# A change to a kernel

A Trainium2 kernel in raw Bass. Each change is traced through the code before it is run; then its result is given, and at the end why.

## The inputs

From the reference program:

~~~python
D_MODEL = 2048
BATCH = 1
SEQ = 512
DEPTH = 2
DEC_BATCH = 8
DEC_SEQ = 1
PAST_LEN = 512
PAGE_SIZE = 128
N_A = DEPTH // 2
N_B = DEPTH - N_A
D_POOL = D_MODEL
POOL_WINDOWS = (2, 4, 8, 16)
N_POOL_GROUPS = len(POOL_WINDOWS)
POOL_GROUP = D_POOL // N_POOL_GROUPS
POOL_BUF = max(POOL_WINDOWS) - 1
HEAD_DIM = 128
N_HEADS = D_MODEL // HEAD_DIM
N_KV = 4
GROUP_REP = N_HEADS // N_KV
D_ATT = N_HEADS * HEAD_DIM
D_KV = N_KV * HEAD_DIM
N_BRANCH = 3
CMP_LEN = 32
CMP_STRIDE = 16
SLC_BLOCK = 64
N_SEL = 8
WINDOW = 512
N_BUCKETS = 32
MAX_DISTANCE = 128
Q_BLOCK = 32
RMS_EPS = 1e-6
SCALE = HEAD_DIM ** -0.5
NEG_INF = -1e30
FORCE_SCORE = 1e9
kernel_name = 'yoco_pool_nsa_decode_step'
~~~

The reference program's inputs, by name, type and shape:

~~~text
x_prompt: float32 [1, 512, 2048]
x_sample: float32 [8, 1, 2048]
state_pool: float32 [1, 8, 15, 2048]
cache_k_cmp: float32 [40, 128, 4, 128]
cache_v_cmp: float32 [40, 128, 4, 128]
cache_k_slc: float32 [40, 128, 4, 128]
cache_v_slc: float32 [40, 128, 4, 128]
state_k_win: float32 [8, 512, 4, 128]
state_v_win: float32 [8, 512, 4, 128]
page_table: int32 [8, 4]
c_prompt: float32 [1, 2048]
c_sample: float32 [8, 2048]
g_norm: float32 [2, 2048]
w_ada: float32 [2, 2048, 6144]
b_ada: float32 [2, 6144]
w_in_a: float32 [1, 2048, 4096]
w_grp: float32 [1, 4, 512, 512]
pool_scale: float32 [1, 2048]
w_out_a: float32 [1, 2048, 2048]
g_kv: float32 [2048]
w_kv: float32 [2048, 3072]
pe_k: float32 [32, 128]
w_ck1: float32 [4096, 128]
w_ck2: float32 [128, 128]
pe_v: float32 [32, 128]
w_cv1: float32 [4096, 128]
w_cv2: float32 [128, 128]
rel_bias: float32 [32, 16]
w_in_b: float32 [1, 2048, 8240]
w_out_b: float32 [1, 2048, 2048]
g_final: float32 [2048]
~~~

## The kernel

This version passes the check below. Parts that the changes do not touch are left out, as marked.

~~~python
from contextlib import ExitStack
import numpy as np
import concourse.bass as bass
from concourse import mybir
F32 = mybir.dt.float32
F32R = mybir.dt.float32r
I32 = mybir.dt.int32
ALU = mybir.AluOpType
ACT = mybir.ActivationFunctionType
AX = mybir.AxisListType
P = 128
DM = 2048
KT = DM // P
TP, TS = 512, 8
T = TP + TS
HT = T // 2
NT = TP // P
ML = 48
NC = 9
NH, NKV, REP, HD = 16, 4, 4, 128
NBR = 3
PB = 15
WINDOWS = (2, 4, 8, 16)
NCMP = 31
CL, CS_ = 32, 16
NPG = 4
GLEN = 1025
SCALE = float(HD) ** -0.5
# ... lines 29 to 65 left out
def wait(eng, sem, value):
    if not (isinstance(value, int) and value <= 0):
        eng.wait_ge(sem, value)
class Own:
    def __init__(self, eng, sem):
        self.eng, self.sem, self.base, self.n = eng, sem, 0, 0
# ... lines 72 to 87 left out
        self.base, self.n = self.start + turns * self.per, 0
def looped(eng, own, turns, body, head=1, tail=0):
    for i in range(head):
        own.turn(i, body)
    if turns > head + tail:
        with eng.Fori(head, turns - tail) as i:
            own.turn(i, body)
    for i in range(turns - tail, turns):
        own.turn(i, body)
    own.ended(turns)
Q_ADA, Q_U, Q_Z, Q_MIX, Q_OA, Q_KV, Q_G, Q_H, Q_OB = 0, 48, 56, 64, 66, 74, 86, 87, 119
D_U, D_Z, D_MIX, D_OA, D_KV, D_G, D_H, D_OB = 0, 8, 16, 24, 32, 44, 45, 77
# ... lines 100 to 102 left out
def build(nc, ins, outs):
    A = ins
    (y_prompt, y_sample, pool_p, k_cmp_p, v_cmp_p, k_slc_p, v_slc_p, k_win_p, v_win_p,
     pool_s, k_cmp_s, v_cmp_s, k_slc_s, v_slc_s, k_win_s, v_win_s) = outs
    with ExitStack() as ctx:
        def sem(name):
            return ctx.enter_context(nc.semaphore(name))
        def dram(name, shape):
            return nc.dram_tensor(name, shape, F32, kind="Internal").ap()
        BASE = 16512
        cursor = [BASE]
        def place(name, shape, dt=F32):
            n = int(np.prod(shape[1:])) * 4
            t = nc.alloc_sbuf_tensor_at(name, list(shape), dt, offset=cursor[0])
            cursor[0] += (n + 31) // 32 * 32
            return t
# ... lines 119 to 121 left out
        CON = place("consts", [P, NCONST])
        MODT = place("modT", [P, 2 * ML, NC])
        AMOD = place("a_mod", [P, 2, KT, NC])
        VECT = place("vecT", [P, 80])
        PTAB = place("page_tab", [1, 32], I32)
        h_at = cursor[0]
        HH = place("h_hi", [P, KT, T], F32R)
        HL = place("h_lo", [P, KT, T], F32R)
        h_end = y_at = cursor[0]
# ... lines 131 to 133 left out
        c_at = cursor[0]
        END = 229368
        cursor[0] = h_at
# ... lines 137 to 144 left out
        cursor[0] = y_at
# ... lines 146 to 150 left out
        cursor[0] = c_at
        HI += [place(f"w_hi{i}", [P, 4, 256], F32R) for i in range(2, 4)]
        LO += [place(f"w_lo{i}", [P, 4, 256], F32R) for i in range(2, 4)]
        cursor[0] = c_at
# ... lines 155 to 162 left out
        cursor[0] = c_at
# ... lines 164 to 168 left out
        cursor[0] = c_at + 2 * 4 * T * 4
# ... lines 170 to 174 left out
        cursor[0] = c_at
        cursor[0] = c_at + 2 * T * 4
        RT = [place(f"resid_tmp{i}", [P, TS]) for i in range(2)]
        ZS = nc.alloc_sbuf_tensor_at("z_pool", [P, KT, T], F32, offset=x_at)
        cursor[0] = c_norm_end
# ... lines 180 to 182 left out
        KCS = place("kc_sample_T", [P, TS, NKV * NCMP])
# ... lines 184 to 186 left out
        cursor[0] = y_at
        KCF = place("k_cmp_T", [P, NKV, T])
        VCF = place("v_cmp_T", [P, NKV, T])
# ... lines 190 to 192 left out
        cursor[0] = h_at
        W1 = [place(f"w_c1_{i}", [P, CL, P]) for i in range(2)]
        PG = [place(f"pages{i}", [P, NPG, 512]) for i in range(2)]
# ... lines 196 to 198 left out
        cursor[0] = y_at + 2 * NKV * T * 4
        W2 = [place(f"w_c2_{i}", [P, P]) for i in range(2)]
        PE_ = [place(f"pe{i}", [CL, P]) for i in range(2)]
        PET = [place(f"pe_T{i}", [P, CL]) for i in range(2)]
        PEC = place("pe_term", [P, 2])
        VCP = place("vc_prompt", [NCMP, NKV, P])
        assert cursor[0] <= y_at + 3 * NKV * T * 4 + 0
        cursor[0] = x_at
        PR = place("probs", [P, 1280])
        PT = place("probs_T", [P, 1280])
        VG = place("v_group", [P, 2, NT, P])
        BH = place("bias_heads", [P, 2, 512])
        ZB = place("z_silu", [P, NBR, 2, T])
        TMP = place("o_times_z", [P, TP])
        assert cursor[0] <= c_at
        cursor[0] = c_at + TS * P * 4
        QS = place("q_heads", [P, 2, TP])
# ... lines 216 to 219 left out
        cursor[0] = keep_end
        SZD = place("z_silu_sample", [P, NBR, NH, TS])
        QD = place("q_sample", [P, NH, TS])
# ... lines 223 to 225 left out
        cursor[0] = h_at
        cursor[0] = h_at
# ... lines 228 to 231 left out
        PTN = place("probs_T_new", [1, 2, P])
# ... lines 233 to 237 left out
        BD = place("bias_sample", [P, 513])
        BCD = place("bias_cmp_sample", [P, NCMP])
        IMP = place("importance", [P, 9])
# ... lines 241 to 255 stand in the diff
        S = [bank(f"work{i}") for i in range(3)]
        O = bank("out_acc")
        g_scr = dram("g_scr", (NH, 2 * GLEN))
        b_scr = dram("b_scr", (NH, P, 512))
        c_scr = dram("c_scr", (NH, NCMP, TP))
# ... lines 261 to 266 stand in the diff
        hi_ready = sem("hi_ready")
# ... lines 268 to 270 left out
        acc_free = sem("acc_free")
# ... lines 272 to 294 left out
        hf_ready = sem("h_full_ready")
# ... lines 296 to 315 left out
        s_cw1 = sem("compress_weights_in")
        s_pt = sem("page_table_in")
        s_pe = sem("pe_turned")
        s_pee = sem("pe_copied")
        s_pg = [sem(f"pages_in{i}") for i in range(4)]
        ctr = sem("pages_turned")
        ctre = [sem(f"pages_turned_copied{i}") for i in range(2)]
        cw1 = sem("hidden_done")
# ... lines 324 to 334 left out
        a_done = sem("scores_done")
        negm = sem("max_ready")
        e_done = sem("exp_done")
        r_ready = sem("row_factor_ready")
# ... lines 339 to 348 stand in the diff
        sd_step = sem("sample_softmax_step")
        sd_exp = sem("sample_exp")
        sd_pe = sem("sample_pe_step")
        sd_ev = sem("sample_copied")
        s_vn = [sem(f"v_new_in{i}") for i in range(2)]
        pv = sem("sample_values_done")
        pve = sem("sample_values_copied")
        ydec = sem("y_sample_ready")
        ys_hi = sem("y_hi_ready")
# ... lines 358 to 365 stand in the diff
            return [ap[:, 0:HT], ap[:, HT:T]]
        def dyn(t, i, n=1):
            return t[:, bass.ds(i, n)] if not isinstance(i, int) else t[:, i:i + n]
        def flat(ap):
            return ap.rearrange("p a n -> p (a n)")
        def cols(w, j, at, n=256):
# ... lines 372 to 375 left out
        kv_out_s = [x[:, x.shape[1] - 1].rearrange("b g d -> b (g d)") for x in (k_cmp_s, v_cmp_s, k_slc_s, v_slc_s, k_win_s, v_win_s)]
        block = ctx.enter_context(nc.Block())
        @block.sync
        def _(sp):
# ... lines 380 to 402 left out
            quads(Q_KV, w_kv, 12)
# ... lines 404 to 411 stand in the diff
                wait(sp, free, value)
                for t in range(NPG):
                    sp.dma_start(PG[i][:, t, :], cache[bass.ds(page[t], 1)].rearrange("o t g d -> (o t) (g d)")).then_inc(s_pg[i], 16)
# ... lines 415 to 420 stand in the diff
                    for j in range(4):
                        load(Q_H + 4 * i + blk, j, cols(w_b, j, blk * DM + i * 256))
# ... lines 423 to 442 left out
            for br in range(2):
                def vals(i, br=br):
                    for s in range(4):
# ... lines 446 to 451 left out
                        else:
                            sp.wait_ge(pv, m - 3)
# ... lines 454 to 459 stand in the diff
            pool.dma_start(CON[:, :], A["consts"]).then_inc(s_con, 16)
            pool.dma_start(CROW[0:1, :], A["c_prompt"]).then_inc(s_rows, 16)
            pool.dma_start(CROW[1:NC, :], A["c_sample"]).then_inc(s_rows, 16)
# ... lines 463 to 528 left out
                pool.wait_ge(s_pooled, g + 1)
# ... lines 530 to 535 stand in the diff
                    pool.wait_ge(tm_ready, n + 1)
                    rows = P if t < NT else TS
                    dst = kv_out_p[i][t * P:(t + 1) * P] if t < NT else kv_out_s[i]
                    pool.dma_start(dst, TM[n % 4][0:rows, :]).then_inc(tm_out[n % 4], 16)
# ... lines 540 to 594 left out
            nc.gpsimd.memset(PX[:, :], 0.0)
# ... lines 596 to 607 stand in the diff
                        b = 4 * i + s
                        pool.wait_ge(dsc, 8 * br + b + 1)
                        q = QD[:, :, :].rearrange("p (g r) b -> p g b r", g=NKV)
                        mk = CON[:, bass.ds(b * 8 + C_MSK, 8)] if not isinstance(b, int) else CON[:, C_MSK + 8 * b:C_MSK + 8 * b + 8]
# ... lines 612 to 635 stand in the diff
        def _(act):
# ... lines 637 to 673 left out
            def rms(r):
                act.wait_ge(sq_used, KT * (r + 1))
                for half in range(2):
                    last = nc.scalar.activation(RMS[:, half * HT:(half + 1) * HT], S[half][:, 0:HT], ACT.Sqrt,
                                                scale=1.0 / DM, bias=CON[:, C_EPS:C_EPS + 1])
                last.then_inc(rms_ready, 1)
            def apply(a):
                l = (0, None, 1, None)[a]
                for k in range(KT + 1):
                    if k < KT:
# ... lines 684 to 689 stand in the diff
                            nc.scalar.activation(HF[k % 3][:, :], TN[k % 2][:, :], ACT.Copy, scale=vec(2, k)).then_inc(hf_ready, 1)
                        else:
                            nc.scalar.activation(HF[k % 3][:, 0:TP], TN[k % 2][:, 0:TP], ACT.Identity,
                                                 scale=AMOD[:, l, k, 0:1], bias=MODT[:, ML * l + k, 0:1]).then_inc(hf_ready, 1)
                    if k and a < 3:
                        act.wait_ge(hf_ready, KT * a + k)
# ... lines 696 to 701 stand in the diff
            rms(0)
            act.wait_ge(amod, 1)
            apply(0)
            def dense_tile(q, d, mm):
                if mm == 0:
                    act.wait_ge(first_done, d + 1)
                else:
                    act.wait_ge(w_used, 4 * q + 4)
# ... lines 710 to 764 left out
            for i, dst in enumerate((KCF, VCF, KS, VF, KW, VF)):
                if i == 5:
                    act.wait_ge(kv_tr, 20)
                def kv_pair(pp, i=i, dst=dst):
# ... lines 769 to 771 left out
                    for mm in range(2):
                        dense_tile(q, d, mm)
                        for half in range(2):
                            to = dyn(dst, 2 * pp + mm)[:, :, half * HT:(half + 1) * HT].rearrange("p o t -> p (o t)")
                            last = nc.scalar.activation(to, D[2 * mm + half][:, 0:HT], ACT.Copy)
                        last.then_inc(acc_free, 1)
                looped(act, o, 2, kv_pair)
            def hidden(n, kv, base):
                act.wait_ge(cw1, n + 1)
# ... lines 781 to 797 stand in the diff
            apply(2)
# ... lines 799 to 816 left out
            def turned(n, u):
                act.wait_ge(b_done, n + 1)
                wait(act, c_done, n)
# ... lines 820 to 869 stand in the diff
                nc.scalar.activation(src, src, ACT.Exp, bias=SST[:, n:n + 1], accum_out=SST[:, 4 + n:5 + n]).then_inc(sd_exp, 1)
            act.wait_ge(ydec, 1)
            for k in range(KT):
                y_hi(1, k)
# ... lines 874 to 879 stand in the diff
            V = nc.vector
# ... lines 881 to 927 left out
            def rstd(r):
# ... lines 929 to 934 stand in the diff
                        if a or k >= 2:
                            dve.wait_ge(hf_ready, KT * a + k - 1)
# ... lines 937 to 942 stand in the diff
            rstd(0)
# ... lines 944 to 1014 left out
            for i, src in enumerate((KCF, VCF, KS, VF, KW, VF)):
                los(Q_KV + 2 * i, 2)
                for t in range(5):
                    n = 5 * i + t
                    rows = P if t < NT else TS
# ... lines 1020 to 1022 left out
                    V.tensor_copy(TM[n % 4][0:rows, :], S[n % 2][0:rows, :]).then_inc(tm_ready, 1)
# ... lines 1024 to 1031 stand in the diff
                    dst = dyn(KCS, b).rearrange("p o n -> p (o n)")
                    V.tensor_copy(dst, O[:, 0:NKV * NCMP]).then_inc(cout, 1)
                else:
# ... lines 1035 to 1048 stand in the diff
            V.tensor_copy(flat(VCP[:, :, :]), O[0:NCMP, :]).then_inc(cout, 1)
            apply(2)
# ... lines 1051 to 1056 left out
            W_AT = [0, 1, 3, 6]
# ... lines 1058 to 1078 left out
            def factor(i, u):
# ... lines 1080 to 1084 left out
                at = 2 * i + (br * NH + hh)
                gate = GT[:, :, bass.ds(at, 1)] if not isinstance(at, int) else GT[:, :, at:at + 1]
                mul = V.tensor_tensor(STAT[:, 8:12], STAT[:, 8:12], gate.rearrange("p t o -> p (t o)"), ALU.mult)
                if u < 2:
# ... lines 1089 to 1094 stand in the diff
                dve.wait_ge(acc_free, 2 * (D_H + 4 * i + br + 1) + hh + 1)
                y = dyn(Y, 2 * i + hh)[:, :, 0:TP].rearrange("p o t -> p (o t)")
                if br == 0:
                    V.tensor_tensor(y, O[:, :], ZB[:, br, hh, 0:TP], ALU.mult).then_inc(o_used, 1)
# ... lines 1099 to 1102 left out
            def heads(i):
                for s in range(17):
                    if s < 16:
                        lo(Q_H + 4 * i + (s + 1) // 4, (s + 1) % 4)
# ... lines 1107 to 1117 stand in the diff
                    for s in range(2):
                        pages_out(16 + 8 * br + 2 * i + s, s)
                looped(dve, o, 4, keys)
            dve.wait_ge(sd_pe, 1)
            o(V.tensor_tensor(SC[:, :], D[3][:, 0:NCMP], BCD[:, :], ALU.add))
            o(V.tensor_reduce(SST[:, 0:1], SC[:, :], AX.X, ALU.max))
            V.tensor_scalar(SST[:, 0:1], SST[:, 0:1], -1.0, None, ALU.mult).then_inc(sd_step, 1)
# ... lines 1125 to 1165 left out
            for br in range(2):
                def vals(i, br=br):
                    for s in range(2):
                        b = 2 * i + s
                        m = 8 * br + b
                        dve.wait_ge(pv, m + 1)
                        V.tensor_copy(dyn(OD[1 + br], b).rearrange("p o h -> p (o h)"), S[s][:, 0:NH]).then_inc(pve, 1)
# ... lines 1173 to 1178 stand in the diff
                o(V.tensor_tensor(dst, OD[br][:, :, :].rearrange("p b h -> p h b"), SZD[:, br, :, :], ALU.mult))
# ... lines 1180 to 1186 left out
            dve.wait_ge(s_xb, 16)
# ... lines 1188 to 1201 stand in the diff
            mm_, tr = nc.tensor.matmul, nc.tensor.transpose
# ... lines 1203 to 1324 left out
            for i, src in enumerate((KCF, VCF, KS, VF, KW, VF)):
# ... lines 1326 to 1329 left out
                for t in range(5):
                    rows = P if t < NT else TS
# ... lines 1332 to 1334 left out
                    for g in range(NKV):
# ... lines 1336 to 1351 stand in the diff
                    for t in range(NPG):
                        last = tr(S[g % 2][:, P * t:P * t + P], PG[slot][:, t, P * g:P * g + P], ident)
                    last.then_inc(ctr, 1)
            def hidden(n, kv, src, peeled=False):
                wait(pe, csr, n)
                for l in range(CL):
                    at = [src[:, :, l:l + 16 * (NCMP - 1) + 1:16]]
                    last = mm_(S[2][:, 0:NKV * NCMP], W1[kv][:, l, :], at[0], start=(l == 0), stop=(l == CL - 1))
                last.then_inc(cw1, 1)
            def second(n, kv, prompt=False):
                pe.wait_ge(csr, n + 1)
                wait(pe, cout, n)
                if kv == 0:
                    last = mm_(O[:, 0:NKV * NCMP], W2[0][:, :], CSIL2[0][:, :], start=True, stop=True)
                elif not prompt:
                    last = mm_(O[0:NKV * NCMP, 0:P], CSIL2[1][:, :], W2[1][:, :], start=True, stop=True)
                else:
# ... lines 1369 to 1387 stand in the diff
                for kk in range(4):
                    last = products(D[0:2], j % 2, kk, 0, HH, HL, 4 * j + kk, j == 0 and kk == 0, j == 3 and kk == 3)
# ... lines 1390 to 1397 left out
            pe.wait_ge(gt_ready, 1)
# ... lines 1399 to 1408 stand in the diff
                    kc = KCP[:, bass.ds(at, NCMP)] if not isinstance(at, int) else KCP[:, at:at + NCMP]
# ... lines 1410 to 1420 left out
            W_AT = [0, 1, 3, 6]
            def turn(i, u):
# ... lines 1423 to 1427 left out
                else:
                    for b, at, j in ((0, 0, 0), (1, 0, 1), (1, 3, 3), (2, 0, 2)):
                        for t in range(j, NT):
                            c = (at + t - j) * P
                            src = (W_AT[t] + j) * P
                            last = tr(S[b][:, c:c + P], PR[:, src:src + P], ident)
                last.then_inc(b_done, 1)
# ... lines 1435 to 1440 stand in the diff
                else:
# ... lines 1442 to 1461 left out
            pe.wait_ge(acc_free, 2 * D_OB)
# ... lines 1463 to 1476 stand in the diff
                        pe.wait_ge(kst, m + 1)
                        for g in range(NKV):
# ... lines 1479 to 1481 left out
                            last = mm_(D[2][r, br:br + 1], q, KN[s % 2][:, g:g + 1], start=False, stop=False, skip_group_check=True)
# ... lines 1483 to 1489 stand in the diff
            pe.wait_ge(sd_ev, 1)
            tr(S[0][0:NKV * NCMP, 0:P], PX[:, :], ident).then_inc(sd_pe, 1)
            pe.wait_ge(sd_ev, 2)
            mm_(S[1][:, 0:9], PTC[:, :], CON[0:NKV * NCMP, C_OVL:C_OVL + 9], start=True, stop=True).then_inc(sd_pe, 1)
# ... lines 1494 to 1497 left out
            for br in range(2):
# ... lines 1499 to 1501 left out
                tr(S[2][0:1, P * br:P * br + P], SD[br][:, 512:513], ident).then_inc(sd_pe, 1)
            for b in range(TS):
                last = mm_(O[:, NH * b:NH * b + NH], VCS[:, b, :], PTG[:, :].rearrange("p (g n) -> p g n", g=NKV)[:, :, 4 * b:4 * b + 4],
                           start=True, stop=True)
# ... lines 1506 to 1538 stand in the diff
_OUTS = [(1, 512, 2048), (8, 1, 2048), (1, 1, 15, 2048)] + [(1, 512, 4, 128)] * 6 + \
    [(1, 8, 15, 2048)] + [(8, 1, 4, 128)] * 4 + [(8, 512, 4, 128)] * 2
def kernel(**inputs):
# ... lines 1542 to 1547 left out
    ins = {n: nc.dram_tensor(f"in_{n}", a.shape, mybir.dt.from_np(a.dtype), kind="ExternalInput").ap() for n, a in arrays.items()}
# ... lines 1549 to 1552 left out
~~~

## The check

Each version is built for the chip and then run in the instruction-level simulator with its race detector on. The run must end, and the outputs must be finite and agree with the reference within bounds. A version can fail by a data race, a semaphore race, a deadlock, NaN or inf, wrong values, a read of memory that it has not written, or a refusal by the build. The simulator fills memory that was never written with NaN and refuses most reads of bytes that still belong to an earlier tile.

## Change 1, to the kernel above

~~~diff
--- before.py
+++ after.py
@@ -241,15 +241,21 @@
         DRP = place("dropped", [P, 3, 7])
         GD = place("gates_sample", [P, NBR])
         SST = place("sample_stats", [P, 16])
-        VN = [place(f"v_new{i}", [1, 512]) for i in range(2)]
         OD = [place(f"o_sample{i}", [P, TS, NH]) for i in range(NBR)]
         OM = place("o_sample_tmp", [P, NH, TS])
         ZERO = place("zeros", [P, P])
         assert cursor[0] <= h_at + 2 * CL * P * 4, cursor[0] - h_at
         cursor[0] = x_at
         PG += [place(f"pages{i}", [P, NPG, 512]) for i in range(2, 4)]
+        VN = [place("v_new0", [1, TS * 512])]
+        assert cursor[0] <= c_at
+        cursor[0] = h_at + 2 * CL * P * 4 + 2 * NPG * 512 * 4
+        VN += [place("v_new1", [1, TS * 512])]
+        assert cursor[0] <= h_end
         cursor[0] = y_at
-        YN = [place(f"y_rows{i}", [P, DM]) for i in range(2)]
+        cursor[0] = h_at
+        YN = [place(f"y_rows{i}", [P, DM]) for i in range(5)]
+        assert cursor[0] <= h_end
         def bank(name):
             return ctx.enter_context(nc.psum_tensor(name, [P, 512], F32))
         D = [bank(f"acc{i}") for i in range(4)]
@@ -261,6 +267,8 @@
         x_scr = dram("x_scr", (P, KT * T))
         vc_scr = dram("vc_scr", (NCMP, NKV * P))
         gd_scr = dram("gd_scr", (NBR, P))
+        bd_scr = dram("bd_scr", (P, 513))
+        bcd_scr = dram("bcd_scr", (P, NCMP))
         ident = CON[:, C_ID:C_ID + P]
         ones = CON[:, C_ONE:C_ONE + P]
         raw_full = [sem(f"raw_full{i}") for i in range(8)]
@@ -339,10 +347,12 @@
         p_ready = sem("probs_ready")
         b_done = sem("probs_turned")
         pt_ready = sem("probs_T_ready")
+        pt2_ready = sem("probs_T_rest_ready")
         c_done = sem("values_done")
         o_used = sem("values_used")
         s_dm = sem("sample_consts_ready")
         s_bd = sem("sample_bias_in")
+        s_bds = sem("sample_bias_rows_out")
         qp_ready = sem("q_one_sample_ready")
         kst = sem("sample_keys_staged")
         dsc = sem("sample_scores_done")
@@ -358,8 +368,8 @@
         ys = sem("y_split")
         s_xb = sem("x_back")
         yn_tr = sem("y_turned")
-        yn_ready = sem("y_rows_ready")
-        yn_out = [sem(f"y_rows_out{i}") for i in range(2)]
+        yn_ready = [sem(f"y_rows_ready{i}") for i in range(2)]
+        yn_out = sem("y_rows_out")
         def vec(v, k):
             return VECT[:, v * KT + k:v * KT + k + 1]
         def halves(ap):
@@ -404,8 +414,6 @@
             for j in range(4):
                 load(Q_G, j, cols(w_b, j, 4 * DM, 48), 48)
             sp.wait_ge(w_used, 4 * Q_G)
-            for i, n in enumerate("kv"):
-                sp.dma_start(W1[i][:, :, :], A[f"w_c{n}1"].rearrange("(l p) n -> p l n", p=P)).then_inc(s_cw1, 16)
             sp.wait_ge(s_pt, 16)
             def page_loads(i, b, free, value, cache):
                 page = [sp.value_load(PTAB[0:1, bass.ds(b * NPG + t, 1)], min_val=0, max_val=cache.shape[0] - 1) for t in range(NPG)]
@@ -415,6 +423,9 @@
             def pages(b):
                 for kv, cache in enumerate((A["cache_k_cmp"], A["cache_v_cmp"])):
                     page_loads(kv, b, ctr, 4 * (2 * b + kv) - 4, cache)
+                    if isinstance(b, int) and b == 0:
+                        w = A["w_c" + "kv"[kv] + "1"]
+                        sp.dma_start(W1[kv][:, :, :], w.rearrange("(l p) n -> p l n", p=P)).then_inc(s_cw1, 16)
             looped(sp, o, TS, pages)
             def heads(i):
                 for blk in range(4):
@@ -454,6 +465,13 @@
                             state_load(s, b, A["state_v_win"])
                 looped(sp, o, 2, vals)
             quads(Q_OB, w_ob, 8, first=1)
+            for t in range(5):
+                for n in (10 + t, 15 + t):
+                    sp.wait_ge(yn_ready[n % 2], n // 2 + 1)
+                rows = P if t < NT else TS
+                dst = y_prompt[0, t * P:(t + 1) * P] if t < NT else y_sample[:, 0]
+                sp.dma_start(dst, YN[t][0:rows, :]).then_inc(yn_out, 16)
+            sp.wait_ge(yn_out, 80)
         @block.gpsimd
         def _(pool):
             o = Own(pool, own["pool"])
@@ -530,6 +548,12 @@
             pool.wait_ge(acc_free, 2 * D_OA)
             pool.wait_ge(s_x0, 16)
             pool.dma_start(flat(X[:, :, :]), x_scr).then_inc(s_x1, 16)
+            for g in range(NKV):
+                for b in range(TS):
+                    r = 32 * g + 4 * b
+                    pool.dma_start(bd_scr[r:r + 4, :], g_scr[4 * g:4 * g + 4, 0:513]).then_inc(s_bds, 16)
+                    pool.dma_start(bcd_scr[r:r + 4, :], g_scr[4 * g:4 * g + 4, 31:31 + 16 * NCMP:16],
+                                   allow_slow_non_contiguous=True).then_inc(s_bds, 16)
             def kv_rows(i):
                 for t in range(5):
                     n = 5 * i + t
@@ -596,12 +620,9 @@
             nc.gpsimd.memset(ZERO[:, :], 0.0).then_inc(s_dm, 1)
             pool.dma_start(GD[:, :], bass.AP(tensor=gd_scr.tensor, offset=0, ap=[[1, P], [P, NBR]]),
                            allow_slow_non_contiguous=True).then_inc(s_bd, 16)
-            for g in range(NKV):
-                for b in range(TS):
-                    r = 32 * g + 4 * b
-                    pool.dma_start(BD[r:r + 4, :], g_scr[4 * g:4 * g + 4, 0:513]).then_inc(s_bd, 16)
-                    pool.dma_start(BCD[r:r + 4, :], g_scr[4 * g:4 * g + 4, 31:31 + 16 * NCMP:16],
-                                   allow_slow_non_contiguous=True).then_inc(s_bd, 16)
+            pool.wait_ge(s_bds, 16 * 64)
+            pool.dma_start(BD[:, :], bd_scr).then_inc(s_bd, 16)
+            pool.dma_start(BCD[:, :], bcd_scr).then_inc(s_bd, 16)
             for br in range(2):
                 def queries(i, br=br):
                     for s in range(4):
@@ -612,24 +633,11 @@
                         mk = mk.unsqueeze(1).unsqueeze(3).broadcast_to([P, NKV, TS, REP])
                         nc.gpsimd.tensor_tensor(QPAD[s % 2][:, :, :].rearrange("p g (b r) -> p g b r", b=TS), q, mk, ALU.mult).then_inc(qp_ready, 1)
                 looped(pool, o, 2, queries)
+            pool.wait_ge(sd_step, 1)
             for br in range(2):
-                def new_values(i, br=br):
-                    for s in range(2):
-                        b = 2 * i + s
-                        wait(pool, pv, 8 * br + b - 1)
-                        src = kv_out_s[3 if br == 0 else 5]
-                        src = src[bass.ds(b, 1)] if not isinstance(b, int) else src[b:b + 1]
-                        pool.dma_start(VN[s][:, :], src).then_inc(s_vn[s], 16)
-                looped(pool, o, 4, new_values)
+                pool.dma_start(VN[br][:, :].rearrange("o (b n) -> o b n", b=TS), kv_out_s[3 + 2 * br].rearrange("(o b) n -> o b n", o=1)).then_inc(s_vn[br], 16)
             pool.wait_ge(ydec, 1)
             pool.dma_start(flat(X[:, :, :]), x_scr).then_inc(s_xb, 16)
-            for t in range(5):
-                pool.wait_ge(yn_ready, 4 * (t + 1))
-                rows = P if t < NT else TS
-                dst = y_prompt[0, t * P:(t + 1) * P] if t < NT else y_sample[:, 0]
-                pool.dma_start(dst, YN[t % 2][0:rows, :]).then_inc(yn_out[t % 2], 16)
-            pool.wait_ge(yn_out[0], 48)
-            pool.wait_ge(yn_out[1], 32)
             pool.wait_ge(s_copy, 48)
             pool.wait_ge(s_uo, 32)
         @block.scalar
@@ -684,6 +692,8 @@
                         act.wait_ge(tn_ready, KT * a + k + 1)
                         if a == 3:
                             nc.scalar.activation(X[:, k, :], TN[k % 2][:, :], ACT.Copy, scale=vec(3, k)).then_inc(hf_ready, 1)
+                            if k % 4 == 3 and k > 3:
+                                y_rows(k // 4 - 1)
                             continue
                         wait(act, h_ready, KT * a + k - 2)
                         if l is None:
@@ -696,6 +706,13 @@
                         if l is not None:
                             act.wait_ge(hfs_ready, KT * (a // 2) + k)
                         nc.scalar.activation(HH[:, k - 1, :], HF[(k - 1) % 3][:, :], ACT.Copy).then_inc(hhi_ready, 1)
+            def y_rows(k4):
+                for n in range(5 * k4, 5 * k4 + 5):
+                    if n % 2 == 1:
+                        t = n % 5
+                        rows = P if t < NT else TS
+                        act.wait_ge(yn_tr, n + 1)
+                        nc.scalar.activation(YN[t][0:rows, 512 * k4:512 * k4 + 512], S[1][0:rows, :], ACT.Copy).then_inc(yn_ready[1], 1)
             act.wait_ge(s_te, 22)
             for i in range(8):
                 squares(0, i)
@@ -781,17 +798,19 @@
                 if base:
                     act.wait_ge(cw2, n - 1)
                 nc.scalar.activation(CSIL2[kv][:, :], S[2][:, 0:NKV * NCMP], ACT.Silu, bias=PEC[:, kv:kv + 1]).then_inc(csr, 1)
-            act.wait_ge(s_pee, 3)
             def pages_out(n, slot):
+                wait(act, cw1, n - 1)
                 for g in (1, 3):
                     act.wait_ge(ctr, 4 * n + g + 1)
                     nc.scalar.activation(RT_T[slot][:, g, :], S[1][:, :], ACT.Copy).then_inc(ctre[1], 1)
+            pages_out(0, 0)
+            act.wait_ge(s_pee, 3)
             def hiddens(b):
                 for kv in range(2):
-                    wait(act, cw1, 2 * b + kv - 1)
-                    pages_out(2 * b + kv, kv)
-                    hidden(2 * b + kv, kv, not isinstance(b, int))
-            looped(act, o, TS, hiddens)
+                    if not (isinstance(b, int) and 2 * b + kv == 15):
+                        pages_out(2 * b + kv + 1, 1 - kv)
+                    hidden(2 * b + kv, kv, not (isinstance(b, int) and b == 0))
+            looped(act, o, TS, hiddens, 1, 1)
             for kv in range(2):
                 hidden(16 + kv, kv, True)
             act.wait_ge(cw2, 18)
@@ -820,50 +839,48 @@
                 if u < 2:
                     nc.scalar.activation(PT[0:NCMP, 0:512], S[0][0:NCMP, :], ACT.Copy).then_inc(pt_ready, 1)
                 else:
-                    nc.scalar.activation(PT[:, 0:512], S[0][:, :], ACT.Copy)
-                    nc.scalar.activation(PT[:, 512:1024], S[1][:, :], ACT.Copy)
-                    nc.scalar.activation(PT[:, 1024:1280], S[2][:, 0:256], ACT.Copy).then_inc(pt_ready, 1)
+                    nc.scalar.activation(PT[:, 0:512], S[0][:, :], ACT.Copy).then_inc(pt_ready, 1)
             act.wait_ge(s_xs, 16)
             def heads(i):
                 for s in range(17):
                     if s < 16:
                         hi(Q_H + 4 * i + (s + 1) // 4, (s + 1) % 4)
-                    if s >= 4 and s % 4 == 0:
-                        blk = s // 4 - 1
-                        for mm in range(2):
-                            dense_tile(Q_H + 4 * i + blk, D_H + 4 * i + blk, mm)
-                            if blk == 0:
-                                wait(act, a_done, 6 * i)
-                                nc.scalar.activation(QS[:, mm, 0:HT], D[2 * mm][:, 0:HT], ACT.Copy, scale=SCALE)
-                                nc.scalar.activation(QS[:, mm, HT:TP], D[2 * mm + 1][:, 0:TP - HT], ACT.Copy, scale=SCALE)
-                                to = dyn(QD, 2 * i + mm).rearrange("p o b -> p (o b)")
-                                nc.scalar.activation(to, D[2 * mm + 1][:, TP - HT:HT], ACT.Copy, scale=SCALE).then_inc(acc_free, 1)
-                            else:
-                                wait(act, o_used, 6 * i)
-                                for half in range(2):
-                                    nc.scalar.activation(ZB[:, blk - 1, mm, half * HT:(half + 1) * HT], D[2 * mm + half][:, 0:HT], ACT.Silu)
-                                to = SZD[:, blk - 1]
-                                to = dyn(to, 2 * i + mm).rearrange("p o b -> p (o b)")
-                                nc.scalar.activation(to, D[2 * mm + 1][:, TP - HT:HT], ACT.Silu).then_inc(acc_free, 1)
+                    if s >= 3 and s % 4 in (3, 0):
+                        mm, blk = (0, s // 4) if s % 4 == 3 else (1, s // 4 - 1)
+                        dense_tile(Q_H + 4 * i + blk, D_H + 4 * i + blk, mm)
+                        if blk == 0:
+                            wait(act, a_done, 6 * i)
+                            nc.scalar.activation(QS[:, mm, 0:HT], D[2 * mm][:, 0:HT], ACT.Copy, scale=SCALE)
+                            nc.scalar.activation(QS[:, mm, HT:TP], D[2 * mm + 1][:, 0:TP - HT], ACT.Copy, scale=SCALE)
+                            to = dyn(QD, 2 * i + mm).rearrange("p o b -> p (o b)")
+                            nc.scalar.activation(to, D[2 * mm + 1][:, TP - HT:HT], ACT.Copy, scale=SCALE).then_inc(acc_free, 1)
+                        else:
+                            wait(act, o_used, 6 * i)
+                            for half in range(2):
+                                nc.scalar.activation(ZB[:, blk - 1, mm, half * HT:(half + 1) * HT], D[2 * mm + half][:, 0:HT], ACT.Silu)
+                            to = dyn(SZD[:, blk - 1], 2 * i + mm).rearrange("p o b -> p (o b)")
+                            nc.scalar.activation(to, D[2 * mm + 1][:, TP - HT:HT], ACT.Silu).then_inc(acc_free, 1)
                     u = (s - 4) // 2
                     if s >= 4 and s % 2 == 0 and u < 6:
                         exps(6 * i + u, u)
                     if s >= 5 and s % 2 == 1:
                         turned(6 * i + (s - 5) // 2, (s - 5) // 2)
             looped(act, o, 8, heads)
+            pages_out(16, 0)
             for br in range(2):
                 def stage(i, br=br):
                     for s in range(2):
                         b = 2 * i + s
                         m = 8 * br + b
-                        pages_out(16 + m, s)
+                        if m < 15:
+                            pages_out(17 + m, 1 - s)
                         act.wait_ge(dsc, m + 1)
                         if br == 0:
                             nc.scalar.activation(KCB[s][:, :], dyn(KCS, b).rearrange("p o n -> p (o n)"), ACT.Copy)
                         kt_ = (KS if br == 0 else KW)
                         kn = kt_[:, :, bass.ds(b + TP, 1)] if not isinstance(b, int) else kt_[:, :, b + TP:b + TP + 1]
                         nc.scalar.activation(KN[s][:, :], kn.rearrange("p g o -> p (g o)"), ACT.Copy).then_inc(kst, 1)
-                looped(act, o, 4, stage)
+                looped(act, o, 4, stage, 4)
             for n in range(3):
                 act.wait_ge(sd_step, n + 1)
                 src = (SC[:, :], SD[0][:, :], SD[1][:, :])[n]
@@ -874,6 +891,7 @@
             act.wait_ge(s_xb, 16)
             resid_pairs(2, Q_OB, True)
             apply(3)
+            y_rows(3)
         @block.vector
         def _(dve):
             o = Own(dve, own["dve"])
@@ -929,6 +947,13 @@
                 dve.wait_ge(rms_ready, r + 1)
                 V.reciprocal(RSTD[:, :], RMS[:, :]).then_inc(rstd_ready, 1)
                 dve.wait_ge(rstd_ready, r + 1)
+            def y_rows(k4):
+                for n in range(5 * k4, 5 * k4 + 5):
+                    if n % 2 == 0:
+                        t = n % 5
+                        rows = P if t < NT else TS
+                        dve.wait_ge(yn_tr, n + 1)
+                        V.tensor_copy(YN[t][0:rows, 512 * k4:512 * k4 + 512], S[0][0:rows, :]).then_inc(yn_ready[0], 1)
             def apply(a):
                 for k in range(KT + 2):
                     if k < KT:
@@ -937,6 +962,8 @@
                             if a in (0, 2):
                                 wait(dve, hfs_ready, KT * (a // 2) + k - 1)
                         V.tensor_tensor(TN[k % 2][:, :], X[:, k, :], RSTD[:, :], ALU.mult).then_inc(tn_ready, 1)
+                    if a == 3 and k in (7, 11, 15, 17):
+                        y_rows({7: 0, 11: 1, 15: 2, 17: 3}[k])
                     if k >= 2 and a < 3:
                         dve.wait_ge(hhi_ready, KT * a + k - 1)
                         V.tensor_tensor(HL[:, k - 2, :], HF[(k - 2) % 3][:, :], HH[:, k - 2, :].bitcast(F32), ALU.subtract).then_inc(h_ready, 1)
@@ -1024,8 +1051,6 @@
             for kv in range(2):
                 dve.wait_ge(s_pe, kv + 1)
                 V.tensor_copy(PET[kv][:, :], S[kv][:, 0:CL]).then_inc(s_pee, 1)
-            dve.wait_ge(s_pe, 3)
-            V.tensor_copy(PEC[:, :], O[:, 0:2]).then_inc(s_pee, 1)
             def compress_out(n, kv, b):
                 dve.wait_ge(cw2, n + 1)
                 if kv == 0:
@@ -1035,14 +1060,23 @@
                     dst = VCS[:, bass.ds(b, 1), :] if not isinstance(b, int) else VCS[:, b:b + 1, :]
                     V.tensor_copy(dst.rearrange("p o n -> p (o n)"), O[0:NKV * NCMP, 0:P]).then_inc(cout, 1)
             def pages_out(n, slot):
+                wait(dve, cw1, n - 1)
                 for g in (0, 2):
                     dve.wait_ge(ctr, 4 * n + g + 1)
                     V.tensor_copy(RT_T[slot][:, g, :], S[0][:, :]).then_inc(ctre[0], 1)
+            pages_out(0, 0)
+            dve.wait_ge(s_pe, 3)
+            V.tensor_copy(PEC[:, :], O[:, 0:2]).then_inc(s_pee, 1)
             def compress(b):
                 for kv in range(2):
-                    pages_out(2 * b + kv, kv)
-                    compress_out(2 * b + kv, kv, b)
-            looped(dve, o, TS, compress)
+                    if not (isinstance(b, int) and 2 * b + kv == 15):
+                        pages_out(2 * b + kv + 1, 1 - kv)
+                    if kv == 0 and not (isinstance(b, int) and b == 0):
+                        compress_out(2 * b - 1, 1, b - 1)
+                    if kv == 1:
+                        compress_out(2 * b, 0, b)
+            looped(dve, o, TS, compress, 1, 1)
+            compress_out(15, 1, 7)
             dve.wait_ge(cw2, 17)
             V.tensor_copy(KCP[:, :], O[:, 0:NKV * NCMP]).then_inc(cout, 1)
             dve.wait_ge(cw2, 18)
@@ -1089,6 +1123,12 @@
                     o(mul)
                     mul = V.tensor_tensor(STAT[:, 8:9], STAT[:, 8:9], CON[:, C_VIS:C_VIS + 1], ALU.mult)
                 mul.then_inc(r_ready, 1)
+            def turned(i, u):
+                n = 6 * i + u
+                dve.wait_ge(b_done, n + 1)
+                dve.wait_ge(c_done, n)
+                V.tensor_copy(PT[:, 512:1024], S[1][:, :])
+                V.tensor_copy(PT[:, 1024:1280], S[2][:, 0:256]).then_inc(pt2_ready, 1)
             def values(i, u):
                 n, br, hh = 6 * i + u, u // 2, u % 2
                 dve.wait_ge(c_done, n + 1)
@@ -1107,11 +1147,13 @@
                     if s >= 4 and s % 2 == 0 and s < 16:
                         softmax(i, (s - 4) // 2)
                         factor(i, (s - 4) // 2)
+                    if s >= 9 and s % 2 == 1:
+                        turned(i, (s - 5) // 2)
                     if s >= 8 and s % 2 == 0:
                         values(i, (s - 8) // 2)
                 values(i, 5)
             looped(dve, o, 8, heads)
-            dve.wait_ge(s_bd, 16 * 65)
+            dve.wait_ge(s_bd, 16 * 3)
             dve.wait_ge(s_dm, 1)
             for br in range(2):
                 def keys(i, br=br):
@@ -1173,6 +1215,10 @@
                 looped(dve, o, 4, vals)
             dve.wait_ge(pve, 16)
             dve.wait_ge(sd_ev, 10)
+            for br in range(2):
+                dve.wait_ge(sd_pe, 9 + br)
+                od = OD[1 + br][:, :, :].rearrange("p b h -> p (b h)")
+                o(V.tensor_tensor(od, od, D[br][:, 0:P], ALU.add))
             yd = Y[:, :, TP:T]
             for br in range(NBR):
                 dst = yd if br == 0 else OM[:, :, :]
@@ -1188,14 +1234,6 @@
             looped(dve, o, 8, resid(1, Q_OB, D_OB), 1, 1)
             rstd(2)
             apply(3)
-            for t in range(5):
-                rows = P if t < NT else TS
-                for k4 in range(4):
-                    n = 4 * t + k4
-                    dve.wait_ge(yn_tr, n + 1)
-                    if t >= 2 and k4 == 0:
-                        dve.wait_ge(yn_out[t % 2], 16 * (t // 2))
-                    V.tensor_copy(YN[t % 2][0:rows, 512 * k4:512 * k4 + 512], S[n % 2][0:rows, :]).then_inc(yn_ready, 1)
         @block.tensor
         def _(pe):
             o = Own(pe, own["pe"])
@@ -1336,16 +1374,9 @@
                         last = tr(S[n % 2][0:rows, P * g:P * g + P], src[:, g, t * P:t * P + rows], ident)
                     last.then_inc(kv_tr, 1)
             pe.wait_ge(s_cw, 16 * 4)
-            pe.wait_ge(s_cw1, 16 * 2)
             pe.wait_ge(tm_ready, 30)
             for kv in range(2):
                 tr(S[kv][:, 0:CL], PE_[kv][:, :], ident[0:CL, 0:CL]).then_inc(s_pe, 1)
-            for kv in range(2):
-                pe.wait_ge(s_pee, kv + 1)
-                for l in range(CL):
-                    last = mm_(O[:, kv:kv + 1], W1[kv][:, l, :], PET[kv][:, l:l + 1], start=(l == 0), stop=(l == CL - 1))
-            last.then_inc(s_pe, 1)
-            pe.wait_ge(s_pee, 3)
             def turn_pages(n, slot):
                 for g in range(NKV):
                     wait(pe, ctre[g % 2], 2 * n + g // 2)
@@ -1369,19 +1400,32 @@
                     for g in range(NKV):
                         last = mm_(O[0:NCMP, P * g:P * g + P], CSIL2[1][:, NCMP * g:NCMP * g + NCMP], W2[1][:, :], start=True, stop=True)
                 last.then_inc(cw2, 1)
+            pe.wait_ge(s_pee, 2)
+            pe.wait_ge(s_pg[0], 64)
+            turn_pages(0, 0)
+            pe.wait_ge(s_cw1, 16 * 2)
+            for kv in range(2):
+                for l in range(CL):
+                    last = mm_(O[:, kv:kv + 1], W1[kv][:, l, :], PET[kv][:, l:l + 1], start=(l == 0), stop=(l == CL - 1))
+            last.then_inc(s_pe, 1)
+            pe.wait_ge(s_pee, 3)
             def compress(b):
                 for kv in range(2):
                     n = 2 * b + kv
-                    pe.wait_ge(s_pg[kv], 64 * (b + 1))
-                    turn_pages(n, kv)
+                    if not (isinstance(b, int) and n == 15):
+                        pe.wait_ge(s_pg[1 - kv], 64 * (b + 1 + kv))
+                        turn_pages(n + 1, 1 - kv)
                     for c in ctre:
                         pe.wait_ge(c, 2 * n + 2)
                     hidden(n, kv, RT_T[kv])
-                    second(n, kv)
-            looped(pe, o, TS, compress)
-            for kv in range(2):
-                hidden(16 + kv, kv, KCF if kv == 0 else VCF)
-                second(16 + kv, kv, True)
+                    if not (isinstance(b, int) and n == 0):
+                        second(n - 1, 1 - kv)
+            looped(pe, o, TS, compress, 1, 1)
+            hidden(16, 0, KCF)
+            second(15, 1)
+            hidden(17, 1, VCF)
+            second(16, 0, True)
+            second(17, 1, True)
             for j in range(4):
                 pe.wait_ge(lo_ready, 4 * Q_G + j + 1)
                 pe.wait_ge(h_ready, 2 * KT + 4 * (j + 1))
@@ -1399,10 +1443,12 @@
             def scores(i, u):
                 n, br, hh = 6 * i + u, u // 2, u % 2
                 g = i // 2
+                if br == 0:
+                    pe.wait_ge(acc_free, 2 * (D_H + 4 * i) + hh + 1)
                 if u == 0:
-                    pe.wait_ge(acc_free, 2 * (D_H + 4 * i + 1))
                     pe.wait_ge(hd_in, 80 * (i + 1))
                 wait(pe, pt_ready, n)
+                wait(pe, pt2_ready, 4 * i + max(0, u - 2))
                 qs = lambda t: QS[:, hh, P * t:P * t + P]
                 if br == 0:
                     at = g * NCMP
@@ -1435,6 +1481,8 @@
             def values(i, u):
                 n, br = 6 * i + u, u // 2
                 pe.wait_ge(pt_ready, n + 1)
+                if u >= 2:
+                    pe.wait_ge(pt2_ready, 4 * i + u - 1)
                 wait(pe, o_used, n)
                 if br == 0:
                     last = mm_(O[:, :], VCG[:, :], PT[0:NCMP, 0:512], start=True, stop=True)
@@ -1463,14 +1511,19 @@
             for b in range(4):
                 last = mm_(D[b][:, :], ZERO[:, :], Y[:, 0, 0:512], start=True, stop=(b < 0), skip_group_check=True)
             last.then_inc(dsc, 2)
+            def turn_next(m):
+                s, i = m % 4, m // 4
+                base = 512 if s < 2 else 0
+                pe.wait_ge(s_pg[s], base + (64 * (i + 1) if i < 2 else 128 + 16 * (i - 1)))
+                turn_pages(16 + m, s)
+            turn_next(0)
             for br in range(2):
                 def keys(i, br=br):
                     for s in range(4):
                         b = 4 * i + s
                         m = 8 * br + b
-                        base = 512 if s < 2 else 0
-                        pe.wait_ge(s_pg[s], base + 64 * (i + 1) if br == 0 else base + 128 + 16 * (i + 1))
-                        turn_pages(16 + m, s)
+                        if m < 15:
+                            turn_next(m + 1)
                         pe.wait_ge(qp_ready, m + 1)
                         for c in ctre:
                             pe.wait_ge(c, 32 + 2 * m + 2)
@@ -1483,7 +1536,7 @@
                             if br == 0:
                                 last = mm_(D[3][r, 0:NCMP], q, KCB[s % 2][:, NCMP * g:NCMP * g + NCMP], start=False, stop=False, skip_group_check=True)
                         last.then_inc(dsc, 1)
-                looped(pe, o, 2, keys)
+                looped(pe, o, 2, keys, 2)
             for b in range(4):
                 last = mm_(D[b][:, :], ZERO[:, :], Y[:, 0, 0:512], start=False, stop=True, skip_group_check=True)
             last.then_inc(sd_pe, 1)
@@ -1506,33 +1559,37 @@
             last.then_inc(sd_pe, 1)
             pe.wait_ge(sd_ev, 9)
             for br in range(2):
+                pe.wait_ge(s_vn[br], 16)
+                for b in range(TS):
+                    for g in range(NKV):
+                        at = 32 * g + 4 * b
+                        last = mm_(D[br][:, NH * b + 4 * g:NH * b + 4 * g + 4], VN[br][:, 512 * b + P * g:512 * b + P * g + P],
+                                   PTN[:, br, at:at + 4], start=True, stop=True)
+                last.then_inc(sd_pe, 1)
+            for br in range(2):
                 def vals(i, br=br):
                     for s in range(4):
                         b = 4 * i + s
                         m = 8 * br + b
                         base = 512 if s < 2 else 0
                         pe.wait_ge(s_pg[s], base + 160 + 64 * (i + 1) if br == 0 else base + 288 + 16 * (i + 1))
-                        pe.wait_ge(s_vn[s % 2], 16 * (4 * br + 2 * i + s // 2 + 1))
                         wait(pe, pve, m - 1)
                         for g in range(NKV):
                             out = S[s % 2][:, 4 * g:4 * g + 4]
                             at = b * 4 + 32 * g
                             for t in range(NPG):
                                 rhs = PTD[br][:, t, bass.ds(at, 4)] if not isinstance(at, int) else PTD[br][:, t, at:at + 4]
-                                mm_(out, PG[s][:, t, P * g:P * g + P], rhs, start=(t == 0), stop=False)
-                            rhs = PTN[:, br, bass.ds(at, 4)] if not isinstance(at, int) else PTN[:, br, at:at + 4]
-                            last = mm_(out, VN[s % 2][:, P * g:P * g + P], rhs, start=False, stop=True)
+                                last = mm_(out, PG[s][:, t, P * g:P * g + P], rhs, start=(t == 0), stop=(t == NPG - 1))
                         last.then_inc(pv, 1)
                 looped(pe, o, 2, vals)
             resid_pairs(2, Q_OB, D_OB, (ys, KT))
             pe.wait_ge(rms_ready, 3)
-            pe.wait_ge(hf_ready, 4 * KT)
-            for t in range(5):
-                rows = P if t < NT else TS
-                for k4 in range(4):
-                    n = 4 * t + k4
-                    if n >= 2:
-                        pe.wait_ge(yn_ready, n - 1)
+            for k4 in range(4):
+                pe.wait_ge(hf_ready, 3 * KT + 4 * (k4 + 1))
+                for t in range(5):
+                    rows = P if t < NT else TS
+                    n = 5 * k4 + t
+                    wait(pe, yn_ready[n % 2], n // 2)
                     for k in range(4):
                         last = tr(S[n % 2][0:rows, P * k:P * k + P], X[:, 4 * k4 + k, t * P:t * P + rows], ident)
                     last.then_inc(yn_tr, 1)
~~~

### Trace

1. Inventory, in diff order.
   - Layout: `VN` becomes two `[1, 4096]` rows, one in the x area and one in the h area. `YN` becomes five tiles at `h_at`.
   - New DRAM `bd_scr` and `bcd_scr`; new semaphores `pt2_ready` and `s_bds`; `yn_ready` becomes a pair and `yn_out` single.
   - Sync: `W1` loads move in between the page loads, and the y stores move to this queue.
   - Pool: bias rows are staged through DRAM, and new values load in two DMAs after `sd_step`.
   - Scalar: `y_rows`, a `cw1` wait inside `pages_out`, page copies one step ahead, `PT` split, `dense_tile` split by mm, `stage` unrolled.
   - Vector: `y_rows`, a `cw1` wait inside `pages_out`, skewed `compress`, `turned`, and an add from `D[br]`.
   - Tensor: skewed `compress`, `turn_next`, new-value matmuls into `D[0:2]`, y transposes ordered k4 first.

2. Space and tenants. `VN[0]` starts at x_at + 16384 and ends at x_at + 32768. The probs group is 5120+5120+4096+4096+12480+2048 = 32960 bytes and is asserted to end by `c_at`, so `VN[0]` fits. `VN[1]` runs from h_at + 49152 to 65536, under 2·33280 = 66560. Five `YN` tiles take 40960 bytes. `VN[1]` may share bytes with `RT_T`, whose placement is left out. The loads follow `pool.wait_ge(sd_step, 1)`, which the vector engine raises after `sd_pe` 1, itself raised after every key matmul. Such reads are then over.

3. Bias staging. 4·8·2 = 64 DMAs raise `s_bds` to 1024, which `pool.wait_ge(s_bds, 16 * 64)` matches. Rows 32g+4b to +4 cover all 128. `s_bd` gets three DMAs, 48, and the vector engine waits for `16 * 3`. The writers of `g_scr` are left out.

4. Does the skewed `compress` wait in a circle? Step n on PE is turn n+1, hidden n, second n-1.
   - First: turn 0 and the PEC matmuls precede the loop. At n=0, `s_pg[1]` ≥ 64, turn 1, hidden 0 with `ctre` ≥ 2. At n=1, `s_pg[0]` ≥ 128, turn 2, hidden 1 with `csr` ≥ 1, second 0.
   - Middle, n=6: scalar and vector `pages_out(7, 1)` need `cw1` ≥ 6, which is hidden 5, issued in the preceding step. second 5 needs `csr` ≥ 6 and `cout` ≥ 5; the vector engine did `compress_out(4)` in its preceding half-trip.
   - Last: n=15 turns nothing, then hidden 16, second 15, hidden 17, second 16, second 17. Scalar `hidden(17)` needs `cw2` ≥ 16, given by second 15.
   
   Within this phase every count is met. `cw1` ends at 16 + 2 = 18.

5. Heads. `pt2_ready` rises four times per i, for u = 2 to 5. `scores` waits for `4 * i + max(0, u - 2)`; at i=0, u=4 that is 2, raised by u=2 and 3. `turned(i, 2)` on vector at s=9 waits `c_done` ≥ 6i+2, so PE values u=1 must be complete; that needs `o_used` from `values(i, 0)`, done at s=8. `scores` for br 0 waits `acc_free` 2(D_H+4i)+hh+1, which matches the mm half that writes `QS[:, hh]`.

6. Where else is `pages_out` called? The new first line in both copies is `wait(act, cw1, n - 1)` and `wait(dve, cw1, n - 1)`. The sample-key phase uses the same function: vector calls `pages_out(16 + 8 * br + 2 * i + s, s)`, and scalar calls `pages_out(16, 0)` and then `pages_out(17 + m, 1 - s)`. So n runs from 16 to 31 and the wait reaches `cw1` ≥ 30.

7. Who raises `cw1` in that phase? The visible increment is `last.then_inc(cw1, 1)` in `hidden`, called for n = 0 to 15 and then 16 and 17. In PE `keys` the completion is `last.then_inc(dsc, 1)`, and `turn_pages` raises `ctr`. The three lines left out inside `keys` stand between `for g in range(NKV):` and the `D[2]` matmul, where `q` and `r` are needed; the change adds no `cw1` increment anywhere. On the printed lines the count stops at 18.

8. The numbers by hand.
   - n=16: `cw1` ≥ 15, passes. n=17, 18 and 19 ask 16, 17 and 18, and pass.
   - n=20, which is m=4: `cw1` ≥ 19 with the count at 18.
   
   Vector reaches it in `keys` at br=0, i=2, s=0. Scalar reaches it in `stage` at m=3, from `pages_out(20, 0)`, before its own `dsc` wait and `kst` increment for m=3. Neither engine can go on.

9. Could another engine free them? PE at m=3 issues turn 20. g=0 and g=1 fit in the two work banks, and g=2 waits for `ctre[0]` ≥ 2·20+1 = 41. It stands at 40, since vector is held before copying page 20. PE stops there; it has no `hidden` left in its program anyway. Pool holds at `sd_step`, or earlier at `dsc`. Sync cannot reach the last y stores. The stop does not depend on timing.

10. Would the missing wait have mattered to `RT_T` in this phase? Turn m+1 is issued after the key matmuls of m-1, and matmuls complete in program order as the Trainium skill's TensorE page states, so `ctr` already orders that reuse. It does not remove the blocked wait.

11. Remaining places. New values: K=1, M=128, N=4, fp32 into disjoint columns of `D[br]`, each with start and stop, so nothing accumulates. The vector add has one PSUM operand. Its `9 + br` threshold depends on increments left out. y rows: with 20 tiles alternating parity, `yn_ready[n % 2]` ≥ n//2 frees each bank. `y_rows(0)` on vector follows TN[7], so scalar reaches its own k=7 call. The stores' waits for n=10+t and 15+t cover both parities.

12. Weighing. The layout, the skew in the prompt phase and the y pipeline close by count. The wait moved into `pages_out` travels into the sample-key phase, where its semaphore is no longer raised: 19 is asked of a count that ends at 18, on both scalar and vector. The run is forecast to stop in the sample keys as a deadlock, unless a left-out line raises `cw1`.

Verdict before the run: it deadlocks (chance of passing: 6 in 100).

### Result

The version deadlocked.

~~~text
DeadlockException: Deadlock detected!
simulate(): machine quiescent with 24 timeline(s) still parked — deadlock:
  core 0 I-15122: parked on SemWait { wait: SyncWait { sync_type: semaphore, id: 174, ant_name: Some("pages_turned_copied0"), wait_mode: sem_ge_imm, wait_value: Some(41), wait_reg: None }, receive_overhead_ns: 29 }
  core 0 I-1522: parked on SemWait { wait: SyncWait { sync_type: semaphore, id: 173, ant_name: Some("pages_turned"), wait_mode: sem_ge_imm, wait_value: Some(84), wait_reg: None }, receive_overhead_ns: 0 }
  core 0 I-17257: parked on SemWait { wait: SyncWait { sync_type: semaphore, id: 176, ant_name: Some("hidden_done"), wait_mode: sem_ge_reg, wait_value: None, wait_reg: Some("DVE_tmp_6530") }, receive_overhead_ns: 11 }
  core 0 I-2831: parked on SemWait { wait: SyncWait { sync_type: semaphore, id: 203, ant_name: Some("sample_scores_done"), wait_mode: sem_ge_imm, wait_value: Some(6), wait_reg: None }, receive_overhead_ns: 35 }
[cut]
~~~

## Trying a fix

Steps 6 to 9 found this. `pages_turned_copied0` at 41 is PE's wait for page 20; the register wait on `hidden_done` is the vector's 19. The scalar's line is cut. Both `pages_out` waits belong only in the prompt callers; `cw1` stops at 18.

~~~diff
--- before.py
+++ after.py
@@ -800,5 +800,4 @@
                 nc.scalar.activation(CSIL2[kv][:, :], S[2][:, 0:NKV * NCMP], ACT.Silu, bias=PEC[:, kv:kv + 1]).then_inc(csr, 1)
             def pages_out(n, slot):
-                wait(act, cw1, n - 1)
                 for g in (1, 3):
                     act.wait_ge(ctr, 4 * n + g + 1)
@@ -809,4 +808,5 @@
                 for kv in range(2):
                     if not (isinstance(b, int) and 2 * b + kv == 15):
+                        wait(act, cw1, 2 * b + kv)
                         pages_out(2 * b + kv + 1, 1 - kv)
                     hidden(2 * b + kv, kv, not (isinstance(b, int) and b == 0))
@@ -1061,5 +1061,4 @@
                     V.tensor_copy(dst.rearrange("p o n -> p (o n)"), O[0:NKV * NCMP, 0:P]).then_inc(cout, 1)
             def pages_out(n, slot):
-                wait(dve, cw1, n - 1)
                 for g in (0, 2):
                     dve.wait_ge(ctr, 4 * n + g + 1)
@@ -1071,4 +1070,5 @@
                 for kv in range(2):
                     if not (isinstance(b, int) and 2 * b + kv == 15):
+                        wait(dve, cw1, 2 * b + kv)
                         pages_out(2 * b + kv + 1, 1 - kv)
                     if kv == 0 and not (isinstance(b, int) and b == 0):
~~~

The prompt phase asks the same counts as before, `2 * b + kv` for page `2 * b + kv + 1`. The sample keys wait only on `ctr`, raised by transposes that PE issues after the key matmuls reading that `RT_T` slot. No count or space changes. The remaining risk lies behind the stop: the `9 + br` threshold on `sd_pe`, the `VN` tenants and the y stores have not yet run, and the first two rest partly on left-out lines. Chance of passing: 77 in 100.

The patched version passed the check.

The run confirms that the page compression, which the try calls the prompt phase although `compress` fills the samples' `KCS` and `VCS`, and the sample keys both end once the waits sit in `hiddens` and `compress`; the patched version was not run on a chip. It cures the fault and gives up no part of the change. "raised by transposes that PE issues after the key matmuls reading that `RT_T` slot" fails for pages 16 and 17: as `RT_T`, their slots were last read by `hidden` 14 and 15, which PE also issues before those pages' transposes, so the order after those reads holds. No run tested either engine's hunk alone.

## Why change 1 failed

The deciding counts are in the code: a wait that asks for more than its semaphore ever receives is never met. A chip would hang too; the Trainium skill's page on debugging hangs lists unsatisfiable semaphore waits as a cause. In the passing kernel scalar's wait stood in `hiddens`, called only for pages up to 15, and vector had none; both relied on `ctr` in the sample keys.

The trace in hindsight. The forecast was right, and steps 6 to 9 decided it. Step 7 rested partly on three left-out lines in `keys`; the deadlock settles that they do not raise `cw1` far enough. Step 9 left open where Pool holds; the wait for 6 on `sample_scores_done` fits Pool's `queries` at b = 5, with `dsc` at 2 + 3 = 5. Step 10 bears on the repair: the patched version has no `cw1` wait in the sample keys and passed with `ctr` ordering the reuse. The left-out points of steps 2, 3 and 11, `RT_T`, the writers of `g_scr` and the `sd_pe` threshold, caused no failure in the patched version's simulator run; that shows nothing for a chip.

To carry over. When a wait is moved or added into a helper, list every caller of the helper and compare the largest value that each will ask for with what the semaphore receives from work that does not itself depend on that wait.
